# A change to a kernel

A Trainium2 kernel in Tile. Each change is traced through the code before it is run; then its result is given, and at the end why.

## The inputs

From the reference program:

~~~python
D_MODEL = 1024
BATCH = 1
SEQ = 512
DEPTH = 2
N_EVEN = (DEPTH + 1) // 2
N_ODD = DEPTH // 2
POOL_WINDOWS = (2, 4, 8, 16)
POOL_GROUPS = 4
POOL_WIDTH = D_MODEL // 2
POOL_GDIM = POOL_WIDTH // POOL_GROUPS
SGU_GROUPS = 4
SGU_WIDTH = D_MODEL // 2
SGU_GDIM = SGU_WIDTH // SGU_GROUPS
SGU_CHUNK = 128
EVEN_IN = POOL_WIDTH + 2 * SGU_WIDTH
EVEN_MIX = POOL_WIDTH + SGU_WIDTH
NSA_HEADS = 8
NSA_KV_GROUPS = 2
NSA_HPG = NSA_HEADS // NSA_KV_GROUPS
NSA_HEAD_DIM = 64
NSA_WIDTH = NSA_HEADS * NSA_HEAD_DIM
NSA_KV_WIDTH = NSA_KV_GROUPS * NSA_HEAD_DIM
CMP_BLOCK = 32
CMP_STRIDE = 16
CMP_HIDDEN = 128
SEL_BLOCK = 64
SEL_TOPK = 16
WINDOW = 512
Q_BLOCK = 128
FORCE_SCORE = 1.0e4
ROPE_THETA = 500000.0
ROPE_DIM = NSA_HEAD_DIM // 4
RET_HEADS = 4
RET_HEAD_DIM = 128
RET_WIDTH = RET_HEADS * RET_HEAD_DIM
RET_CHUNK = 128
RET_THETA = 10000.0
ODD_IN = NSA_WIDTH + 6 * NSA_KV_WIDTH + 3 * NSA_HEADS + 4 * RET_WIDTH
ODD_MIX = NSA_WIDTH + RET_WIDTH
NEG_INF = -1.0e30
SEG = 128
def setup_inputs(seed=0):
    out = dict(first_inputs(seed))
    for name, value in second_inputs(seed + 1).items():
        if name != "x":
            out[name + "_2"] = value
    return out
def setup_inputs(seed=0):
    import zlib
    import numpy as np
    out = dict(_drawn_inputs(seed))
    spreads = {}
    factors = {'ev_sgu_ln_b': 4.5,
     'od_cmp_k_pos': 8.0,
     'attn_norm_2': 3.878,
     'out_norm_dil_2': 5.611,
     'out_norm_fox_2': 5.974,
     'ffn_norm_2': 7.216,
     'b_router_group_2': 8.0,
     'b_router_expert_2': 8.0,
     'final_norm_2': 2.728}
    for name, (base, spread) in spreads.items():
        noise = np.random.default_rng([zlib.crc32(name.encode()), seed]).standard_normal(out[name].shape)
        drawn = base * np.exp(spread * noise) if base else spread * noise
        out[name] = __import__('jax').numpy.asarray(drawn.astype(out[name].dtype))
    for name, factor in factors.items():
        out[name] = (out[name] * factor).astype(out[name].dtype)
    return out
~~~

## The kernel

This version passes the check below. Parts that the changes do not touch are left out, as marked.

~~~python
import contextlib
import math
import numpy as np
import concourse.bass as bass
import concourse.tile as tile
from concourse import mybir
from concourse.bass import ds
from concourse.masks import make_identity
F32 = mybir.dt.float32
F32R = mybir.dt.float32r
BF16 = mybir.dt.bfloat16
I32 = mybir.dt.int32
U32 = mybir.dt.uint32
# ... lines 14 to 16 left out
PSUM = bass.MemoryType.PSUM
DRAM = bass.MemoryType.DRAM
P = 128
T = 512
NT = T // P
D = 1024
KD = D // P
FF = 2816
NEG = -1.0e30
HALF = (slice(0, 512), slice(512, 1024))
NE = 32
CAP = 64
def shape_constants():
# ... lines 30 to 33 left out
    for g, w in enumerate((2, 4, 8, 16)):
# ... lines 35 to 51 left out
    c["c_tok"] = np.concatenate([ind, zeta], axis=1).astype(f)
# ... lines 53 to 55 left out
    large = 16 + (np.log(d1 / f(16)) / f(math.log(2048 / 16)) * f(16)).astype(np.int32)
    bucket = np.where(dist < 16, dist, np.minimum(large, 31))
    mult = (dist <= 128).astype(int) + (dist % 4 == 0) + (dist % 16 == 0)
    oh = np.zeros((35, 640), f)
    for j in range(640):
        if dist[j] >= 0 and mult[j] > 0:
            oh[bucket[j], j] = 1.0
            if mult[j] > 1:
                oh[30 + mult[j], j] = 1.0
        else:
            oh[34, j] = 1.0
    c["c_bucket"] = oh
# ... lines 68 to 74 stand in the diff
def bcast(ap, parts, cols, offset=0):
    return bass.AP(tensor=ap.tensor, offset=ap.offset + offset, ap=[[0, parts], [1, cols]])
class Builder:
    def __init__(self, tc, A, out):
        self.tc, self.nc, self.A, self.out = tc, tc.nc, A, out
        self.n = 0
        self.open = []
    def pool(self, name, bufs=1, side=None, space=None):
        kw = dict(name=name, bufs=bufs, reuse_waits="tile")
        if side:
            kw["side"] = side
        if space is not None:
            kw["space"] = space
            if space == DRAM:
                kw.pop("reuse_waits")
        p = self.tc.alloc_tile_pool(**kw)
        self.open.append(p)
# ... lines 92 to 98 left out
    def uid(self, s):
        self.n += 1
        return f"{s}_{self.n}"
    def ps(self, tag="mm"):
        return self.psp.tile([P, 512], F32, tag=tag, name=self.uid(tag), bufs=self.psb[tag])
    def psum(self, **bufs):
        if self.psp is not None:
# ... lines 106 to 108 left out
    def t(self, pool, tag, shape, dt=F32, bufs=None):
        kw = {} if bufs is None else {"bufs": bufs}
        return pool.tile(shape, dt, tag=tag, name=self.uid(tag), **kw)
    def load_unit(self, parts):
        raw = self.t(self.wp, "raw", [P, 2048], F32, bufs=self.RAW)
        for off, a, b, src in parts:
            self.nc.sync.dma_start(raw[:, off:off + a * b].rearrange("p (a b) -> p a b", a=a), src)
        return raw
    def split_w(self, raw, n=2048):
        hi = self.t(self.wp, "whi", [P, 2048], F32R, bufs=self.HL)
        lo = self.t(self.wp, "wlo", [P, 2048], F32R, bufs=self.HL)
        with contextlib.ExitStack() as es:
            for ins in self.hold:
                es.enter_context(self.tc.issue_after(ins.ins))
            self.nc.scalar.activation(hi[:, :n], raw[:, :n], AF.Copy)
            self.nc.vector.tensor_tensor(lo[:, :n], raw[:, :n], hi[:, :n].bitcast(F32), op=ALU.subtract)
        return hi, lo
    def col_unit(self, w, c0, n=256):
        raw = self.load_unit([(0, KD, n, w[:, c0:c0 + n].rearrange("(k p) n -> p k n", p=P))])
        hi, lo = self.split_w(raw, KD * n)
        v = lambda z: z[:, :KD * n].rearrange("p (k n) -> p k n", k=KD)
        return v(hi), v(lo)
    def row_load(self, w, r0, c0=0, n=1024):
        k = 2048 // n
        return self.load_unit([(0, k, n, w[r0:r0 + k * P, c0:c0 + n].rearrange("(k p) n -> p k n", p=P))])
    def row_unit(self, w, r0, c0=0, n=1024, raw=None):
        k = 2048 // n
        hi, lo = self.split_w(self.row_load(w, r0, c0, n)) if raw is None else raw
        v = lambda z: z.rearrange("p (k n) -> p k n", k=k)
        return v(hi), v(lo)
    def mm3(self, out, l, r, first, last):
        mm = self.nc.tensor.matmul
        mm(out, l[0], r[0], start=first, stop=False)
        mm(out, l[0], r[1], start=False, stop=False)
        mm(out, l[1], r[0], start=False, stop=last)
    def rstd(self, ss, n, scale, eps, tag="rs"):
        r = self.t(self.sm, tag, [P, 2], F32, bufs=4)
        self.nc.gpsimd.tensor_scalar(r[:, :n], ss, scale, eps, op0=ALU.mult, op1=ALU.add)
        r2 = self.t(self.sm, tag + "2", [P, 2], F32, bufs=4)
        self.nc.gpsimd.tensor_tensor(r2[:, :n], r[:, :n], self.mhalf[:, :n], op=ALU.pow)
        return r2[:, :n]
    def gain(self, ap, off=0, bufs=2):
        g = self.t(self.bp, "gain", [P, D], F32, bufs=bufs)
        self.nc.sync.dma_start(g, bcast(ap, P, D, off))
        return g
    def to_T(self, src, tt, dst, kb0=0, n=None):
        nc = self.nc
        n = n or src.shape[-1] // P
        for j in range(0, n, 4):
            m = min(4, n - j)
            p = self.ps("tp")
            for i in range(m):
                nc.tensor.transpose(p[:, i * P:(i + 1) * P], src[:, (j + i) * P:(j + i + 1) * P], self.ident)
            pv = p[:, :m * P].rearrange("p (k n) -> p k n", k=m)
            h = dst[0][:, kb0 + j:kb0 + j + m, tt * P:(tt + 1) * P]
            l = dst[1][:, kb0 + j:kb0 + j + m, tt * P:(tt + 1) * P]
            a = nc.scalar.activation(h, pv, AF.Copy)
            b = nc.vector.tensor_tensor(l, pv, h.bitcast(F32), op=ALU.subtract)
        return a, b
    def mean_sq(self, ss, j, src, q=None):
        if q is None:
            q = self.t(self.bp, "sq", [P, 512], F32, bufs=2)
        self.nc.scalar.activation(q, src, AF.Square, scale=D ** -0.5, accum_out=ss[:, j:j + 1])
    def rstd_d(self, ss, tag):
        r = self.t(self.sm, tag, [P, 1], F32, bufs=4)
        self.nc.gpsimd.tensor_scalar(r, ss[:, 0:1], ss[:, 1:2], 1e-6, op0=ALU.add, op1=ALU.add)
        r2 = self.t(self.sm, tag + "2", [P, 1], F32, bufs=4)
        self.nc.gpsimd.tensor_tensor(r2, r, self.mhalf[:, 0:1], op=ALU.pow)
        return r2
    def pre_norm(self, tt, g, dst):
        nc = self.nc
        ss = self.t(self.sm, "ss", [P, 2], F32, bufs=4)
        h = self.t(self.bp, "hn", [P, D], F32, bufs=2)
        for j, c in enumerate(HALF):
            self.mean_sq(ss, j, self.x[:, tt, c])
# ... lines 184 to 191 stand in the diff
        self.nc.vector.tensor_tensor(m[:, HALF[j]], src, g[:, HALF[j]], op=ALU.mult)
    def post_norm(self, tt, m, ss):
        r = self.rstd_d(ss, "rp")
        for c in HALF:
            xs = self.x[:, tt, c]
            self.nc.vector.scalar_tensor_tensor(xs, m[:, c], r, xs, op0=ALU.mult, op1=ALU.add)
    def out_proj(self, w, act, part, finish, order):
        for hf in range(2):
            un = [self.row_unit(w, 512 * o, 512 * hf, 512) for o in order]
            piece = lambda p, tt, j, k: self.mm3(p, [a[:, k, tt * P:(tt + 1) * P] for a in act[order[j]]],
                                                 [z[:, k, :] for z in un[j]], j == 0 and k == 0, j == 1 and k == 3)
            if hf == 0:
                pv = [self.ps() for _ in range(NT)]
                for j in range(2):
                    for tt in range(NT):
                        for k in range(4):
                            piece(pv[tt], tt, j, k)
                for tt in range(NT):
                    part(tt, 0, pv[tt])
# ... lines 211 to 221 left out
    def ffn(self, layer, h, finish):
        nc = self.nc
        wg, wu, wd = (self.A[k][layer] for k in ("ffn_w_gate", "ffn_w_up", "ffn_w_down"))
        fp = self.pool("ffn")
        macc = self.t(fp, "macc", [P, NT, D])
        NCH = FF // 256
        pend = []
        def up(c):
            g = self.col_unit(wg, c * 256)
            u = self.col_unit(wu, c * 256)
            hh = self.t(fp, "hidh", [P, 2, T], F32R, bufs=3)
            hl = self.t(fp, "hidl", [P, 2, T], F32R, bufs=3)
            spans = [(0, 256), (256, 512)] if c == 0 else [(0, 512)]
            pg = [self.ps() for _ in range(2)]
            pu = [self.ps() for _ in range(2)]
            for a, b in spans:
                for (wt, pt) in ((g, pg), (u, pu)):
                    for f in range(2):
                        for k in range(KD):
                            self.mm3(pt[f][:, a:b], [z[:, k, f * P:(f + 1) * P] for z in wt],
                                     [z[:, k, a:b] for z in h], k == 0, k == KD - 1)
            for f in range(2):
                s = self.t(fp, "silu", [P, T], bufs=2)
                nc.scalar.activation(s, pg[f], AF.Silu)
                hf = self.t(fp, "hidf", [P, T], bufs=2)
                nc.vector.tensor_tensor(hf, pu[f], s, op=ALU.mult)
                nc.scalar.activation(hh[:, f, :], hf, AF.Copy)
                nc.vector.tensor_tensor(hl[:, f, :], hf, hh[:, f, :].bitcast(F32), op=ALU.subtract)
            return c, hh, hl
        def down(items, last):
            un = [self.row_unit(wd, c * 256) for c, _, _ in items]
            n = 2 * len(items)
            for tt in range(NT):
                halves = []
                for hf in range(2):
                    p = self.ps("px")
                    for k in range(n):
                        _, hh, hl = items[k // 2]
                        self.mm3(p, [z[:, k % 2, tt * P:(tt + 1) * P] for z in (hh, hl)],
                                 [z[:, k % 2, hf * 512:(hf + 1) * 512] for z in un[k // 2]], k == 0, k == n - 1)
                    m = macc[:, tt, hf * 512:(hf + 1) * 512]
                    if items[0][0] == 0:
                        nc.vector.tensor_copy(m, p)
                    else:
                        nc.vector.tensor_tensor(m, p, m, op=ALU.add)
                    halves.append(m)
                if last:
                    if tt:
                        finish(tt - 1, held)
                    held = halves
            if last:
                finish(NT - 1, held)
# ... lines 274 to 280 left out
    def even(self, h, mix):
        nc, A = self.nc, self.A
# ... lines 283 to 292 left out
        pw = self.t(ep, "pw", [P, 4, P])
# ... lines 294 to 299 left out
        pv = []
        for kh in range(2):
            hi, lo = self.row_unit(w, kh * 512, 1024, 512, None if kh else self.ahead)
            for tt in range(NT):
                if kh == 0:
                    pv.append(self.ps())
                for k in range(4):
                    kb = kh * 4 + k
                    self.mm3(pv[tt], [z[:, kb, tt * P:(tt + 1) * P] for z in h], [z[:, k, :] for z in (hi, lo)],
                             kb == 0, kb == KD - 1)
        for tt in range(NT):
# ... lines 311 to 321 left out
        p = self.ps("px")
# ... lines 323 to 325 left out
        nc.gpsimd.affine_select(wm, wm, pattern=[[0, 4], [1, P]], compare_op=ALU.is_ge, fill=0.0, base=0,
                                channel_multiplier=-1)
# ... lines 328 to 337 left out
            py = self.ps("px")
# ... lines 339 to 378 left out
                p = self.ps("tp")
# ... lines 380 to 389 left out
    def angles(self, pool, freq, n, name, half_sin):
# ... lines 391 to 399 left out
        for which, shift in ((0, 0.25), (1, 0.0)):
# ... lines 401 to 412 left out
            rv = r.rearrange("p (a b) -> p a b", a=NT)
# ... lines 414 to 420 left out
    def nat_proj(self, w, c0, n, h):
        pv = []
        for kh in range(2):
            raw = self.load_unit([(0, 4, n, w[kh * 512:(kh + 1) * 512, c0:c0 + n].rearrange("(k p) n -> p k n", p=P))])
            hl = [z[:, :4 * n].rearrange("p (k n) -> p k n", k=4) for z in self.split_w(raw, 4 * n)]
            for tt in range(NT):
                if kh == 0:
                    pv.append(self.ps())
                for k in range(4):
                    kb = kh * 4 + k
# ... lines 431 to 434 left out
        nc, A = self.nc, self.A
        self.tabs = self.pool("tabs", side="right")
        tp = self.pool("angtmp", side="right")
# ... lines 438 to 447 left out
    def odd_ret(self, h, mb):
        nc, A = self.nc, self.A
# ... lines 450 to 457 left out
        def two(c0, c1):
            pv = [self.ps() for _ in range(NT)]
# ... lines 460 to 466 left out
        def project(pr):
# ... lines 468 to 479 left out
            pv = two(1304 + o, 1816 + o)
# ... lines 481 to 489 left out
                tp = self.ps("tp")
# ... lines 491 to 497 left out
            pv = two(2328 + o, 2840 + o)
# ... lines 499 to 508 left out
                p = self.ps("px")
# ... lines 510 to 520 left out
                po = self.ps("px")
# ... lines 522 to 553 left out
    def nsa(self, np_, cp, h, mixp, mid):
        nc, A = self.nc, self.A
# ... lines 556 to 564 left out
        gate = self.t(np_, "gate", [P, NT, 24])
# ... lines 566 to 579 left out
        pv = self.nat_proj(w, 512, 512, h)
        for tt in range(NT):
# ... lines 582 to 586 left out
            tp = self.ps("tp")
            nc.tensor.transpose(tp[:, 0:P], n[:, 256:384], self.ident)
            for i in range(2):
                tq = self.ps("tp")
# ... lines 591 to 602 left out
        pv = self.nat_proj(w, 1024, 280, h)
        for tt in range(NT):
# ... lines 605 to 610 left out
            tp = self.ps("tp")
# ... lines 612 to 616 left out
        pv = self.nat_proj(w, 0, 512, h)
# ... lines 618 to 632 left out
            tp = self.ps("tp")
            nc.tensor.transpose(tp[:, 0:16], pos, self.ident[0:16, 0:16])
            nc.vector.tensor_copy(x2[i][:, 2, 0:32:2], tp[:, 0:16])
            ph.append(self.ps("px"))
# ... lines 637 to 643 left out
        for tt in range(NT):
# ... lines 645 to 649 left out
            tp = self.ps("tp")
# ... lines 651 to 662 left out
                pk = self.ps("px")
# ... lines 664 to 674 left out
                    pk = self.ps("px")
# ... lines 676 to 680 left out
        at = self.pool("att")
        o8 = lambda z: z.rearrange("p (a b) -> p a b", a=8)
        S = {}
        def compressed(qt):
            qs = slice(qt * P, (qt + 1) * P)
            st = {}
            def scores():
# ... lines 688 to 699 left out
                sm = self.t(at, "csm", [P, 8], bufs=2)
# ... lines 701 to 705 left out
            def turn():
                tp = self.ps("tp")
                for g in range(2):
                    nc.tensor.transpose(tp[:, g * P:(g + 1) * P],
                                        st["e"].rearrange("p a b -> p (a b)")[:, g * P:(g + 1) * P], self.ident)
                st["ct"] = ct = self.t(at, "ct", [P, 256])
                nc.scalar.activation(ct, tp[:, 0:256], AF.Copy)
            def values():
                S[qt] = o = self.t(at, "o", [P, 512], bufs=2)
                av = self.ps("px")
# ... lines 716 to 720 left out
        def selected(qt, br, b):
# ... lines 722 to 738 left out
            def turn():
                st["et"] = [self.keys_first(at, st["e"][g], nk, g) for g in range(2)]
            def values():
                if b == 0:
                    S[key].append(self.ps("px"))
# ... lines 744 to 769 left out
        self.hold = self.marks[-HOLD_N]
# ... lines 771 to 791 left out
        tp = self.ps("tp")
# ... lines 793 to 807 left out
        for kb in range(qt + 1):
# ... lines 809 to 814 left out
        po = self.ps("px")
# ... lines 816 to 818 left out
    def bias_rows(self):
        nc, A = self.nc, self.A
        bp = self.pool("bias", side="right")
# ... lines 822 to 834 left out
            p = self.ps("tp")
# ... lines 836 to 855 left out
    def halves(self, raw, n=2048, step=1024):
# ... lines 857 to 862 left out
    def pair_piece(self, pool, w, c0, b, h, sets):
# ... lines 864 to 867 left out
        def run(u):
# ... lines 869 to 872 left out
            for which in range(2):
# ... lines 874 to 878 left out
                rows = [slice(0, 64), slice(64, 128)]
# ... lines 880 to 916 left out
    def forget_piece(self, pool, w, h, box):
        nc, A = self.nc, self.A
        def load():
            return [self.load_unit([(0, KD, 8, w[:, 3072:3080].rearrange("(k p) n -> p k n", p=P))])]
        def run(u):
# ... lines 922 to 929 left out
            V, S, G = nc.vector, nc.scalar, nc.gpsimd
# ... lines 931 to 941 left out
            def turn():
                st["p"] = q = self.ps("tp")
                for tt in range(NT):
                    nc.tensor.transpose(q[:, 8 * tt:8 * tt + 8], row[:, tt * P:(tt + 1) * P], self.ident[0:8, 0:8])
                V.tensor_copy(x, q[:, 0:32])
# ... lines 947 to 987 left out
    def stream(self, pieces):
# ... lines 989 to 995 left out
        for n, (_, _, run, *at) in enumerate(pieces):
# ... lines 997 to 999 left out
            nxt, steps, more = None, [], n + 1 < len(pieces)
            for i, _ in enumerate(run(u)):
                if more and i >= at:
                    nxt, steps = split(n + 1)
# ... lines 1004 to 1009 left out
            if more:
                nxt, steps = split(n + 1)
# ... lines 1012 to 1014 left out
    def item(self, pool, b, qt, sets, v, bias, mask, o, S):
# ... lines 1016 to 1018 left out
        st = {}
# ... lines 1020 to 1036 left out
        def turn():
            st["et"] = [self.keys_first(pool, st["e"][i], nk, i) for i in range(2)]
        def values():
            if qt == 0:
                S[b] += (self.ps("px"),)
# ... lines 1042 to 1047 left out
        def back():
            _, _, a = S[b]
            rc = self.t(pool, "rc", [P, NT, 2], bufs=2)
            nc.vector.reciprocal(rc, S[b][0])
            po = self.ps("tp")
# ... lines 1053 to 1058 left out
    def second(self, h, src):
        nc, A = self.nc, self.A
# ... lines 1061 to 1064 left out
        at = self.pool("att2")
# ... lines 1066 to 1069 left out
        for tt, p in enumerate(self.nat_proj(w, 1024, 512, h)):
            nc.scalar.activation(v[:, tt, :], p, AF.Copy)
        vals[0].append(v)
        self.psum(mm=3, sc=2, tp=2, px=1)
# ... lines 1074 to 1121 left out
        for a in range(2):
            S, B = {}, {}
# ... lines 1124 to 1130 left out
        with self.tc.manual_schedule(engines={mybir.EngineType.PE, mybir.EngineType.DVE, mybir.EngineType.Activation}):
# ... lines 1132 to 1136 left out
            for n in range(len(items) + 3):
# ... lines 1138 to 1146 left out
                if n >= 3:
                    a, b, qt, _, _ = items[n - 3]
# ... lines 1149 to 1167 left out
                for m in (1, 2):
                    if n + m < len(items) and items[n + m][2] == 0:
                        a, b, _, _, B = items[n + m]
# ... lines 1171 to 1190 left out
        self.droom = [self.t(self.mixd, f"mixd{e}", [P, 2, D]) for e in range(2)]
# ... lines 1192 to 1194 left out
    def iota(self, pool, tag, n):
        i = self.t(pool, tag + "i", [P, n], I32)
        self.nc.gpsimd.iota(i, pattern=[[1, n]], base=0, channel_multiplier=0)
        f = self.t(pool, tag, [P, n])
        self.nc.vector.tensor_copy(f, i)
        return f
    def logits(self, h, rt, wr):
        nc = self.nc
        hT = self.t(rt, "hT", [P, KD, P])
        for j in range(2):
            p = self.ps("tp")
            for i in range(4):
                nc.tensor.transpose(p[:, i * P:(i + 1) * P], h[:, (4 * j + i) * P:(4 * j + i + 1) * P], self.ident)
            pv = p.rearrange("p (a b) -> p a b", a=4)
# ... lines 1209 to 1213 left out
        for k in range(KD):
            nc.tensor.matmul(p[:, 0:36], hT[:, k, :], wr[:, k, :], start=k == 0, stop=k == KD - 1)
        return p
    def route(self, tt, p, rt, br, st):
# ... lines 1218 to 1222 left out
        nc.vector.tensor_reduce(nm, L[:, 0:4], axis=AX.X, op=ALU.max, negate=True)
        nc.vector.memset(pg, -1.0)
        self.last_act = nc.scalar.activation(pg[:, 0:4], L[:, 0:4], AF.Exp, bias=nm, accum_out=s)
# ... lines 1226 to 1228 left out
        i8, gi, og = t("i8", 8, U32), t("gi", 1), t("og", 4)
# ... lines 1230 to 1232 left out
        nc.vector.tensor_scalar(og, st["iota"][:, 0:4], gi, None, op0=ALU.is_equal)
        tmp = self.t(rt, "tmp", [P, 4, 8], bufs=2)
        nc.vector.tensor_tensor(tmp, L[:, 4:36].rearrange("p (a b) -> p a b", a=4),
                                og.unsqueeze(2).to_broadcast([P, 4, 8]), op=ALU.mult)
        sel, j8 = t("sel", 8), t("j8", 8, U32)
        v8 = self.t(rt, "v8", [P, 8], bufs=4)
        ex = self.t(rt, "ex", [P, 2], bufs=4)
        nc.vector.tensor_reduce(sel, tmp.rearrange("p a b -> p b a"), axis=AX.X, op=ALU.add)
# ... lines 1241 to 1243 left out
        nc.vector.scalar_tensor_tensor(ex, gi.to_broadcast([P, 2]), 8.0, ex, op0=ALU.mult, op1=ALU.add)
        E = st["E"][:, tt]
        nc.vector.tensor_tensor(E, st["iota"].unsqueeze(1).to_broadcast([P, 2, NE]),
                                ex.unsqueeze(2).to_broadcast([P, 2, NE]), op=ALU.is_equal)
        nc.vector.tensor_tensor(st["Eb"][:, tt, :], E[:, 0, :], E[:, 1, :], op=ALU.add)
        return m8, v8, ex
    def gates(self, tt, rt, got, st):
        nc = self.nc
        t = lambda tag, n, dt=F32: self.t(rt, tag, [P, n], dt, bufs=2)
        E = st["E"]
        m8, v8, _ = got
        e1, s2, cw = t("e1", 2), t("rs2", 1), t("cw", NE)
        nc.gpsimd.tensor_scalar(e1, v8[:, 0:2], v8[:, 0:1], None, op0=ALU.subtract)
        self.last_act = nc.scalar.activation(e1, e1, AF.Exp, accum_out=s2)
        nc.vector.reciprocal(s2, s2)
        nc.gpsimd.tensor_scalar(st["wt"][:, tt, :], e1, s2, m8[:, 0:1], op0=ALU.mult, op1=ALU.mult)
        nc.gpsimd.tensor_scalar(cw, E[:, tt, 0, :], st["wt"][:, tt, 0:1], None, op0=ALU.mult)
        self.last_dve = nc.vector.scalar_tensor_tensor(cw, E[:, tt, 1, :], st["wt"][:, tt, 1:2], cw, op0=ALU.mult,
                                                       op1=ALU.add)
        cv = cw.rearrange("p (a b) -> p a b", b=2)
        nc.gpsimd.tensor_copy(st["cw"][:, tt, :, 0:2], cv)
        nc.gpsimd.tensor_tensor(st["cw"][:, tt, :, 2:4], cv, st["cw"][:, tt, :, 0:2].bitcast(F32), op=ALU.subtract)
        nc.gpsimd.tensor_tensor(st["wo"][:, tt, :], st["wt"][:, tt, :], st["ov"][:, tt, :], op=ALU.mult)
    def place(self, tt, rt, got, st):
        nc = self.nc
        ex = got[2]
        E = st["E"]
        t = lambda tag, n, dt=F32: self.t(rt, tag, [P, n], dt, bufs=2)
        q = self.ps("tp")
        for u in range(tt + 1):
            nc.tensor.matmul(q[:, 0:NE], st["ones"] if u < tt else st["tri"], st["Eb"][:, u, :], start=u == 0,
                             stop=u == tt)
        pr = self.t(rt, "pr", [P, 2, NE], bufs=2)
        rk, ov = t("rk", 2), st["ov"][:, tt, :]
        nc.vector.tensor_tensor(pr, q[:, 0:NE].unsqueeze(1).to_broadcast([P, 2, NE]), E[:, tt], op=ALU.mult)
        nc.vector.tensor_reduce(rk, pr, axis=AX.X, op=ALU.add)
        nc.vector.tensor_scalar(ov, rk, float(CAP), None, op0=ALU.is_ge)
        nc.vector.scalar_tensor_tensor(rk, ov, -1.0e6, rk, op0=ALU.mult, op1=ALU.add)
        self.last_dve = nc.vector.scalar_tensor_tensor(st["slot"][:, tt, :], ex, float(CAP), rk, op0=ALU.mult, op1=ALU.add)
    def pick(self, g, tt, st, s1):
        nc = self.nc
        sl = self.t(self.sm, "sl", [P, 2], bufs=4)
        a = self.t(self.hp, "sa", [P, 256], bufs=2)
        nc.vector.tensor_scalar(sl, st["slot"][:, tt, :], float(-256 * g), None, op0=ALU.add)
# ... lines 1288 to 1299 stand in the diff
            for hf in range(2):
                p = self.ps()
                for k in range(4):
                    self.mm3(p, [a[:, k, tt * P:(tt + 1) * P] for a in act], [z[:, k, :] for z in un[hf]], k == 0, k == 3)
                if tt:
                    finish[hf](tt - 1)
                part(tt, hf, p)
        for f in finish:
            f(NT - 1)
# ... lines 1309 to 1343 stand in the diff
            if tt:
                self.place(tt - 1, rt, got[tt - 1], st)
                self.pick(0, tt - 1, st, s1)
                with self.tc.issue_after(self.last_dve.ins):
                    got.append(self.route(tt, p, rt, br, st))
                self.gates(tt - 1, rt, got[tt - 1], st)
            else:
                got.append(self.route(tt, p, rt, br, st))
        def part(tt, j, p):
# ... lines 1353 to 1364 stand in the diff
        p = self.ps("tp")
        for tt in range(NT):
            nc.tensor.matmul(p[:, 0:NE], st["ones"], st["Eb"][:, tt, :], start=tt == 0, stop=tt == NT - 1)
        st["cnt"] = self.t(hp, "cnt", [P, NE + 1], I32)
        nc.vector.tensor_copy(st["cnt"][:, 0:NE], p[:, 0:NE])
        cm = self.t(rt, "cm", [P, 1])
        nc.vector.tensor_reduce(cm, p[:, 0:NE], axis=AX.X, op=ALU.max)
# ... lines 1372 to 1465 stand in the diff
            for f in range(2):
                nc.tensor.transpose(tp[:, f * P:(f + 1) * P], he[:, f * P:(f + 1) * P], self.ident)
            heT = self.t(mp, "heT", [P, 256], bufs=2)
            nc.scalar.activation(heT, tp[:, 0:256], AF.Copy)
            dn = [self.ps() for _ in range(2)]
            for hf in range(2):
                for f in range(2):
                    for e in range(2):
                        nc.tensor.matmul(dn[hf][64 * e:64 * e + 64, :], heT[:, f * P + 64 * e:f * P + 64 * e + 64],
                                         rv[e][:, f, hf * 512:(hf + 1) * 512], start=f == 0, stop=f == 1)
            ye = []
            for hf in range(2):
                yh, yl = (z[p % 2 * 2 + hf] for z in self.yroom)
                nc.scalar.activation(yh, dn[hf], AF.Copy)
                nc.vector.tensor_tensor(yl, dn[hf], yh.bitcast(F32), op=ALU.subtract)
# ... lines 1481 to 1487 stand in the diff
                    n = 0
                    for i in range(2):
                        for z in ye[i][hf]:
                            nc.tensor.matmul(p, ST[i][:, tt * P:(tt + 1) * P], z, start=n == 0, stop=n == 3)
                            n += 1
                    xs = self.x[:, tt, hf * 512:(hf + 1) * 512]
                    nc.vector.tensor_tensor(xs, p, xs, op=ALU.add)
                if then and tt:
                    then(tt - 1)
# ... lines 1497 to 1520 stand in the diff
        g = self.t(self.wp, "raw", [P, 2048], F32, bufs=self.RAW)
        nc.scalar.dma_start(g[:, :D], bcast(self.A["final_norm_2"], P, D))
        room = []
        def tile_out(tt):
            if tt % 2 == 0:
                room.append(self.t(self.wp, "raw", [P, 2048], F32, bufs=self.RAW))
            h = room[-1][:, tt % 2 * D:(tt % 2 + 1) * D]
            ss = self.t(self.sm, "ss", [P, 2], F32, bufs=4)
            for j, c in enumerate(HALF):
                self.mean_sq(ss, j, self.x[:, tt, c], h[:, c])
            r = self.rstd_d(ss, "rq")
            for c in HALF:
# ... lines 1533 to 1539 stand in the diff
        hT = self.t(op, "ohT", [P, KD, T])
# ... lines 1541 to 1547 stand in the diff
                    nc.tensor.transpose(p[:, i * P:(i + 1) * P], hn[:, (4 * j + i) * P:(4 * j + i + 1) * P],
                                        self.ident)
                nc.scalar.activation(hT[:, 4 * j:4 * j + 4, tt * P:(tt + 1) * P],
                                     p.rearrange("p (a b) -> p a b", a=4), AF.Copy)
            t = self.t(op, "owt", [P, NE], bufs=2)
            nc.vector.tensor_scalar(t, st["E"][:, tt, 0, :], st["wo"][:, tt, 0:1], None, op0=ALU.mult)
            nc.vector.scalar_tensor_tensor(wo[:, tt, :], st["E"][:, tt, 1, :], st["wo"][:, tt, 1:2], t,
                                           op0=ALU.mult, op1=ALU.add)
        with tc.For_i(0, NE, 1) as e:
            c = nc.values_load(st["cnt"][0:1, ds(e, 1)], min_val=0, max_val=T)
            with tc.If(c > CAP):
# ... lines 1559 to 1566 stand in the diff
                he = self.t(op, "ohe", [P, 2, T])
                for f in range(2):
                    pg, pu = self.ps(), self.ps()
                    for w, p in ((g, pg), (u, pu)):
                        for k in range(KD):
                            nc.tensor.matmul(p, w[:, k, f * P:(f + 1) * P], hT[:, k, :], start=k == 0,
                                             stop=k == KD - 1)
                    nc.scalar.activation(he[:, f, :], pg, AF.Silu)
                    nc.vector.tensor_tensor(he[:, f, :], pu, he[:, f, :], op=ALU.mult)
                for tt in range(NT):
                    for hf in range(2):
                        p = self.ps()
                        for f in range(2):
                            nc.tensor.matmul(p, he[:, f, tt * P:(tt + 1) * P], d[:, f, hf * 512:(hf + 1) * 512],
# ... lines 1581 to 1584 left out
    def split_act(self, src, dst, kb):
        self.nc.scalar.activation(dst[0][:, kb, :], src, AF.Copy)
        self.nc.vector.tensor_tensor(dst[1][:, kb, :], src, dst[0][:, kb, :].bitcast(F32), op=ALU.subtract)
    def new_act(self, pool, tag):
        return (self.t(pool, tag + "h", [P, KD, T], F32R), self.t(pool, tag + "l", [P, KD, T], F32R))
    def setup(self):
        nc, A = self.nc, self.A
        self.RAW, self.HL, self.PE, self.PT = 3, 3, 4, 4
        self.hold = ()
        self.marks = []
        self.base = self.pool("base")
        self.sm = self.pool("small")
        self.wp = self.pool("wp")
        self.ap_ = self.pool("act")
        self.psp = None
        self.psum(mm=4, tp=2, px=2)
        self.dr = self.pool("dram", space=DRAM)
        self.ident = self.t(self.base, "ident", [P, P])
        make_identity(nc, self.ident)
        self.mhalf = self.t(self.base, "mhalf", [P, 8])
        nc.gpsimd.memset(self.mhalf, -0.5)
        self.identb = self.t(self.base, "identb", [P, P], BF16)
        nc.gpsimd.tensor_copy(self.identb, self.ident)
        self.cmask = self.t(self.base, "cmask", [P, P], BF16)
        nc.gpsimd.memset(self.cmask, 0.0)
        nc.gpsimd.affine_select(self.cmask, self.cmask, pattern=[[-1, P]], compare_op=ALU.is_ge, fill=NEG, base=0,
                                channel_multiplier=1)
    def build(self):
        nc, A = self.nc, self.A
        self.setup()
        g = self.open_x(A["x"][0], first=A["ln_mix_pre"][0:1, :], w=(A["ev_w_in"][0], 0, 1024, 512))
        h = self.new_act(self.ap_, "act")
        after = [self.spread]
        for tt in range(NT):
            with self.tc.issue_after(after[0].ins):
                self.pre_norm(tt, g, h)
            after.append(self.moved[0])
            if tt:
                after.pop(0)
            if tt == 0:
                with self.tc.issue_after(self.moved[0].ins), self.tc.issue_after(self.moved[1].ins):
                    self.ahead = self.split_w(self.ahead)
        with self.tc.issue_after(self.moved[0].ins), self.tc.issue_after(self.moved[1].ins):
# ... lines 1628 to 1636 left out
        h = self.ffn_block(0, h, "ln_mix_pre", D)
# ... lines 1638 to 1653 left out
        self.bp = self.pool(self.uid("bnd"))
        self.x = self.t(self.xp, "x", [P, NT, D])
        g = None
        for tt in range(NT):
# ... lines 1658 to 1665 left out
                    p = self.ps("px")
# ... lines 1667 to 1674 left out
    def boundary(self, wname, mix, post, post_off, pre, pre_off, src, order=(0, 1)):
        A = self.A
        self.open_x(src)
        gp = self.gain(A[post], post_off)
        gq = self.gain(A[pre], pre_off)
        h = self.new_act(self.ap_, "act")
        mp = self.pool("mout")
        m = [self.t(mp, f"m{tt}", [P, D]) for tt in range(NT)]
        ss = [self.t(mp, f"ss{tt}", [P, 2]) for tt in range(NT)]
        def part(tt, j, p):
            self.post_part(j, m[tt], ss[tt], p, gp)
        hn = []
# ... lines 1687 to 1690 left out
        self.hold = ()
        self.done(mp)
        return h
    def ffn_block(self, layer, h, pre, pre_off):
        A = self.A
# ... lines 1696 to 1698 left out
        gq = self.gain(A[pre], pre_off)
        box = []
        def fin(tt, halves):
# ... lines 1702 to 1704 left out
            ss = self.t(self.sm, "sp", [P, 2], F32, bufs=4)
# ... lines 1706 to 1725 left out
    arrays, A = {}, {}
# ... lines 1727 to 1730 left out
        A[name] = nc.dram_tensor(key, a.shape, mybir.dt.from_np(a.dtype), kind="ExternalInput").ap()
# ... lines 1732 to 1738 left out
~~~

## The check

Each version is built for the chip and then run in the instruction-level simulator with its race detector on. The run must end, and the outputs must be finite and agree with the reference within bounds. A version can fail by a data race, a semaphore race, a deadlock, NaN or inf, wrong values, a read of memory that it has not written, or a refusal by the build. The simulator fills memory that was never written with NaN and refuses most reads of bytes that still belong to an earlier tile. Tile gives a tile its slot at its first write; tiles of one tag take their slots in the order in which the code first writes them, while other ready work may be reordered; a deadlock over slots is found when the kernel is built.

## Change 1, to the kernel above

~~~diff
--- before.py
+++ after.py
@@ -68,7 +68,7 @@
     c["c_mult"] = np.repeat(np.array([[math.log(2.0)], [math.log(3.0)], [NEG]], f), 8, axis=1)
     return c
 HOLD_N = 8
-FIRST = ("mm",) * 4 + ("px",) * 2
+UNITS = ("raw",) * 3 + ("whi", "wlo") * 3
 LAG = (0, 1, 2)
 QUOTA = ((16, 6.5), (26, 3.75), (35, 2.0))
 G_CHUNK = [float(np.exp(P * np.log1p(-np.exp2(-5.0 - h)))) for h in range(4)]
@@ -184,8 +184,18 @@
         r = self.rstd_d(ss, "rq")
         for j, c in enumerate(HALF):
             nc.vector.scalar_tensor_tensor(h[:, c], self.x[:, tt, c], r, g[:, c], op0=ALU.mult, op1=ALU.mult)
-            if dst is not None:
-                self.moved = self.to_T(h[:, c], tt, dst, 4 * j)
+            self.moved = self.to_T(h[:, c], tt, dst, 4 * j) if dst is not None else None
+        return h
+    def routed_norm(self, tt, g):
+        ss = self.t(self.sm, "ss", [P, 2], F32, bufs=4)
+        h = self.t(self.bp, "hn", [P, D], F32, bufs=2)
+        for j, c in enumerate(HALF):
+            self.mean_sq(ss, j, self.x[:, tt, c])
+        r = self.rstd_d(ss, "rq")
+        v = lambda z: z.rearrange("t (p k) -> t p k", k=KD)
+        for j, c in enumerate(HALF):
+            self.nc.vector.scalar_tensor_tensor(h.rearrange("t (k p) -> t p k", k=KD)[:, 64 * j:64 * j + 64, :],
+                                                v(self.x[:, tt, c]), r, v(g[:, c]), op0=ALU.mult, op1=ALU.mult)
         return h
     def post_part(self, j, m, ss, src, g):
         self.mean_sq(ss, j, src)
@@ -1288,12 +1298,6 @@
         nc.vector.tensor_scalar(a, st["iota256"], sl[:, 0:1], None, op0=ALU.is_equal)
         self.last_dve = nc.vector.scalar_tensor_tensor(s1[:, tt, :], st["iota256"], sl[:, 1:2], a, op0=ALU.is_equal,
                                                        op1=ALU.add)
-    def send(self, h2, s1, tt, kbs, ps):
-        for kb, p in zip(kbs, ps):
-            pv = p.rearrange("p (e x s) -> p e x s", e=2, x=4)
-            for i, o in ((0, pv[:, :, 0:4:3, :]), (1, pv[:, :, 1:3, :])):
-                self.nc.tensor.matmul(o, h2[i][:, tt, kb * P:(kb + 1) * P], s1[:, tt, :], start=tt == 0 and i == 0,
-                                      stop=tt == NT - 1 and i == 1)
     def second_out(self, un, act, part, finish):
         un = [[z.rearrange("p (k n) -> p k n", k=4) for z in y] for y in un]
         for tt in range(NT):
@@ -1309,35 +1313,46 @@
     def tail(self, mix, fox):
         nc, A = self.nc, self.A
         hp = self.hp = self.pool("h2", side="right")
-        h2 = [self.t(hp, f"h2{i}", [P, NT, D], F32R) for i in range(2)]
+        hd = self.hd = self.dr.tile([T + 1, D], F32, tag="hd", name="hd")
         st = {"wt": self.t(hp, "wt", [P, NT, 2]), "wo": self.t(hp, "wo", [P, NT, 2]),
               "ov": self.t(hp, "ov", [P, NT, 2]),
               "slot": self.t(hp, "slot", [P, NT, 2]), "E": self.t(hp, "E", [P, NT, 2, NE]),
               "Eb": self.t(hp, "Eb", [P, NT, NE], BF16), "ones": self.t(hp, "ones", [P, P], BF16),
               "tri": self.t(hp, "tri", [P, P], BF16)}
-        st["cw"] = self.t(hp, "cw", [P, NT, NE // 2, 4], F32R)
+        st["cw"] = self.t(hp, "cw", [P, NT, NE // 2, 6], F32R)
         st["iota"] = self.iota(hp, "iota", NE)
         st["iota256"] = self.iota(hp, "iota256", 256)
         nc.gpsimd.memset(st["ones"], 1.0)
         nc.gpsimd.affine_select(st["tri"], st["ones"], pattern=[[1, P]], compare_op=ALU.is_gt, fill=0.0, base=0,
                                 channel_multiplier=-1)
+        ti = self.t(hp, "ti", [P, NT], I32)
+        nc.gpsimd.iota(ti, pattern=[[P, NT]], base=-T, channel_multiplier=1)
+        tf = self.t(hp, "tf", [P, NT, 2])
+        nc.gpsimd.memset(tf, 0.0)
+        nc.vector.tensor_copy(tf[:, :, 0], ti)
+        for tt in range(NT):
+            nc.vector.tensor_copy(st["cw"][:, tt, :, 4:6], tf[:, tt:tt + 1, :].to_broadcast([P, NE // 2, 2]))
+        none = self.t(hp, "none", [1, D])
+        nc.gpsimd.memset(none, 0.0)
+        nc.sync.dma_start(hd[T:T + 1, :], none)
+        self.droom += [self.t(hp, f"down{e}", [P, 2, D]) for e in range(2)]
+        self.units = 0
+        weights = [self.load_up(p) for p in range(2)]
+        downs = [self.load_down(p) for p in range(2)]
         self.psum(mm=4, tp=2, px=2)
         self.bp = self.pool(self.uid("bnd"))
         rt = self.pool("route")
         wr = self.t(rt, "wr", [P, KD, 36])
         br = self.t(rt, "br", [P, 36])
         for n, c0, c1 in (("group", 0, 4), ("expert", 4, 36)):
-            nc.scalar.dma_start(wr[:, :, c0:c1], A[f"w_router_{n}_2"][0].rearrange("(k p) n -> p k n", p=P))
+            nc.scalar.dma_start(wr[:, :, c0:c1], A[f"w_router_{n}_2"][0].rearrange("(p k) n -> p k n", p=P))
             nc.scalar.dma_start(br[:, c0:c1], bcast(A[f"b_router_{n}_2"], P, c1 - c0))
         gq = self.gain(A["ffn_norm_2"], 0, 1)
         left, got = [], []
         s1 = self.t(hp, "s1", [P, NT, 256], F32R)
         def normed(tt):
-            if tt == 0:
-                self.load_down(0)
-            hh = self.pre_norm(tt, gq, None)
-            nc.scalar.activation(h2[0][:, tt, :], hh, AF.Copy)
-            nc.gpsimd.tensor_tensor(h2[1][:, tt, :], hh, h2[0][:, tt, :].bitcast(F32), op=ALU.subtract)
+            hh = self.routed_norm(tt, gq)
+            nc.gpsimd.dma_start(hd[tt * P:(tt + 1) * P, :], hh)
             left.append(hh)
         def routed(tt):
             p = self.logits(left.pop(0), rt, wr)
@@ -1353,12 +1368,8 @@
             xs = self.x[:, tt, HALF[j]]
             nc.vector.tensor_tensor(xs, p, xs, op=ALU.add)
         self.second_out(fox, mix, part, (normed, routed))
-        first = [self.ps(tag) for tag in FIRST]
-        for tt in range(NT - 1):
-            self.send(h2, s1, tt, range(len(FIRST)), first)
         self.place(NT - 1, rt, got[NT - 1], st)
         self.pick(0, NT - 1, st, s1)
-        self.send(h2, s1, NT - 1, range(len(FIRST)), first)
         with self.tc.issue_after(self.last_dve.ins):
             self.gates(NT - 1, rt, got[NT - 1], st)
         self.hold = ()
@@ -1372,94 +1383,96 @@
         nc.vector.tensor_copy(st["cnt"][:, NE:], cm)
         self.done(rt)
         self.done(self.bp)
-        self.moe(h2, st, s1, first)
+        self.moe(st, s1, weights, downs)
         self.done(self.mixd)
         most = nc.values_load(st["cnt"][0:1, NE:NE + 1], min_val=0, max_val=T)
         with self.tc.If(most > CAP):
-            self.overflow(h2, st)
+            self.overflow(st)
             again = self.final()
             for tt in range(NT):
                 again(tt)
         self.done(hp)
     def load_down(self, p):
-        if p < NE // 2 - 1:
-            rv = self.droom
-        else:
-            rv = [self.t(self.wp, "raw", [P, 2048], F32, bufs=self.RAW).rearrange("p (k n) -> p k n", k=2)
-                  for _ in range(2)]
+        rv = self.droom[p % 2 * 2:p % 2 * 2 + 2]
         for e in range(2):
-            self.nc.sync.dma_start(rv[e], self.A["w_expert_down_2"][0][2 * p + e].rearrange("(k p) n -> p k n", p=P))
+            self.nc.sync.dma_start(rv[e], self.A["w_expert_down_2"][0][2 * p + e].rearrange("(p k) n -> p k n", k=2))
         return rv
-    def moe(self, h2, st, s1, first):
-        nc, A = self.nc, self.A
-        wg, wu = (A[f"w_expert_{k}_2"][0] for k in ("gate", "up"))
-        rv = self.droom
+    def load_up(self, p):
+        out = []
+        for half in range(2):
+            out.append([])
+            for e in range(2):
+                tag = UNITS[self.units % len(UNITS)]
+                self.units += 1
+                u = self.t(self.wp, tag, [P, 2, 4, 256], F32, bufs=self.RAW if tag == "raw" else self.HL)
+                for j, k in enumerate(("gate", "up")):
+                    w = self.A[f"w_expert_{k}_2"][0][2 * p + e].rearrange("(p k) n -> p k n", k=KD)
+                    self.nc.sync.dma_start(u[:, j], w[:, 4 * half:4 * half + 4, :])
+                out[-1].append(u)
+        return out
+    def moe(self, st, s1, weights, downs):
+        nc = self.nc
         mp = self.pool("moe")
         NG, NPAIR = NE // 4, NE // 2
-        grp = {}
+        grp, rows = {}, {}
         def dispatch(g):
             if g:
                 for tt in range(NT):
                     self.pick(g, tt, st, s1)
-            hg = []
-            for kb in range(KD):
-                if g == 0 and kb < len(first):
-                    p = first[kb]
-                else:
-                    p = self.ps("px")
-                    for tt in range(NT):
-                        self.send(h2, s1, tt, (kb,), (p,))
-                t = self.t(mp, "hg", [P, 4, P], F32R, bufs=9)
-                nc.scalar.activation(t.rearrange("p a b -> p (a b)"), p, AF.Copy)
-                hg.append(t)
             ST, ws = [], []
             for i in range(2):
-                p = self.ps("tp")
-                for tt in range(NT):
-                    nc.tensor.transpose(p[:, tt * P:(tt + 1) * P], s1[:, tt, i * P:(i + 1) * P].bitcast(F32),
-                                        self.ident)
-                s = self.t(mp, "ST", [P, T], F32R, bufs=3)
-                nc.scalar.activation(s, p, AF.Copy)
                 pw = self.ps("tp")
                 for tt in range(NT):
-                    nc.tensor.matmul(pw[:, 0:4], s1[:, tt, i * P:(i + 1) * P], st["cw"][:, tt, 2 * g + i, :],
+                    nc.tensor.matmul(pw[:, 0:6], s1[:, tt, i * P:(i + 1) * P], st["cw"][:, tt, 2 * g + i, :],
                                      start=tt == 0, stop=tt == NT - 1)
+                ix = self.t(mp, "ix", [P, 1], U32, bufs=4)
+                nc.vector.tensor_scalar(ix, pw[:, 4:5], float(T), None, op0=ALU.add)
+                xg = self.t(mp, "xg", [P, D], bufs=3)
+                nc.gpsimd.indirect_dma_start(xg, None, self.hd[:, :], bass.IndirectOffsetOnAxis(ap=ix, axis=0))
+                rows[2 * g + i] = xg
                 w = self.t(mp, "ws", [P, 1], bufs=4)
                 wl = self.t(mp, "wsl", [P, 2], bufs=2)
                 nc.scalar.activation(wl, pw[:, 2:4], AF.Copy)
                 for j in range(2):
                     r = slice(64 * j, 64 * j + 64)
                     nc.vector.tensor_tensor(w[r], pw[r, j:j + 1], wl[r, j:j + 1], op=ALU.add)
+                ws.append(w)
+            for i in range(2):
+                p = self.ps("tp")
+                for tt in range(NT):
+                    nc.tensor.transpose(p[:, tt * P:(tt + 1) * P], s1[:, tt, i * P:(i + 1) * P].bitcast(F32),
+                                        self.ident)
+                s = self.t(mp, "ST", [P, T], F32R, bufs=4)
+                nc.scalar.activation(s, p, AF.Copy)
                 ST.append(s)
-                ws.append(w)
-            grp[g] = (hg, ST, ws)
-        def gate_up(p):
-            hg, ST, ws = grp[p // 2]
-            t = self.t(mp, "mt", [P, 512], bufs=1)
-            gu = self.t(mp, "mgu", [P, 512], bufs=2)
-            for e in range(2):
-                E = 2 * p + e
-                ee = E % 4
-                ps = self.ps()
-                for half in range(2):
-                    r = slice(half * 512, half * 512 + 512)
-                    raw = self.t(self.wp, "raw", [P, 2048], F32, bufs=self.RAW)
-                    rv = raw.rearrange("p (k n) -> p k n", k=4)
-                    for j, w in enumerate((wg, wu)):
-                        nc.sync.dma_start(rv[:, :, j * 256:(j + 1) * 256], w[E, r, :].rearrange("(k p) n -> p k n", p=P))
-                    hl = [z.rearrange("p (k n) -> p k n", k=4) for z in self.split_w(raw)]
-                    for k in range(4):
-                        kb = half * 4 + k
-                        for i in range(2):
-                            nc.tensor.matmul(ps, hg[kb][:, ee, :], hl[i][:, k, :], start=kb == 0 and i == 0,
-                                             stop=kb == KD - 1 and i == 1)
-                m, o = (slice(0, 64), slice(64, P)) if e == 0 else (slice(64, P), slice(0, 64))
-                nc.scalar.activation(t[m, :], ps[o, :], AF.Copy)
-                nc.vector.tensor_tensor(gu[m, :], ps[m, :], t[m, :], op=ALU.add)
+            grp[g] = (ST, ws)
+        def turn(p):
+            xg = rows.pop(p)
+            hT = self.t(mp, "mhT", [P, KD, P], bufs=2)
+            for j in range(2):
+                tp = self.ps("tp")
+                for i in range(4):
+                    nc.tensor.transpose(tp[:, i * P:(i + 1) * P], xg[:, (4 * j + i) * P:(4 * j + i + 1) * P], self.ident)
+                pv = tp.rearrange("p (a b) -> p a b", a=4)
+                if j:
+                    nc.scalar.activation(hT[:, 4:8, :], pv, AF.Copy)
+                else:
+                    nc.vector.tensor_copy(hT[:, 0:4, :], pv)
+            return hT
+        def gate_up(p, hT, u):
+            ws = grp[p // 2][1]
+            ps = self.ps()
+            for kb in range(KD):
+                for e in range(2):
+                    r = slice(64 * e, 64 * e + 64)
+                    nc.tensor.matmul(ps[r, :].rearrange("p (j n) -> p j n", j=2), hT[:, kb, r], u[kb // 4][e][:, :, kb % 4, :],
+                                     start=kb == 0, stop=kb == KD - 1)
             s = self.t(mp, "msi", [P, 256], bufs=2)
-            nc.scalar.activation(s, gu[:, 0:256], AF.Silu)
+            nc.scalar.activation(s, ps[:, 0:256], AF.Silu)
             he = self.t(mp, "mhe", [P, 256], bufs=2)
-            nc.vector.scalar_tensor_tensor(he, s, ws[p % 2], gu[:, 256:512], op0=ALU.mult, op1=ALU.mult)
+            v = lambda z: z.rearrange("t (p k) -> t p k", k=2)
+            nc.vector.scalar_tensor_tensor(he.rearrange("t (k p) -> t p k", k=2), v(s), ws[p % 2], v(ps[:, 256:512]),
+                                           op0=ALU.mult, op1=ALU.mult)
             return he
         def down(p, he, rv):
             tp = self.ps("tp")
@@ -1481,7 +1494,7 @@
                 ye.append((yh, yl))
             return ye
         def combine(g, ye, then=None):
-            ST = grp[g][1]
+            ST = grp[g][0]
             for tt in range(NT):
                 for hf in range(2):
                     p = self.ps("px")
@@ -1497,24 +1510,30 @@
             if then:
                 then(NT - 1)
         dispatch(0)
-        self.hold = (self.last_act, self.last_dve)
-        he = gate_up(0)
-        self.hold = ()
+        he = gate_up(0, turn(0), weights[0])
+        weights.append(self.load_up(2))
+        dispatch(1)
+        hT = turn(1)
         ye, last = [], None
         for p in range(NPAIR):
             nxt = None
             if p + 1 < NPAIR:
-                if (p + 1) % 2 == 0:
-                    dispatch((p + 1) // 2)
-                nxt = gate_up(p + 1)
+                nxt = gate_up(p + 1, hT, weights[p + 1])
+                if p + 3 < NPAIR:
+                    weights.append(self.load_up(p + 3))
+                if p + 2 < NPAIR:
+                    hT = turn(p + 2)
             else:
                 last = self.final()
-            ye.append(down(p, he, rv))
-            rv = nxt and self.load_down(p + 1)
+            ye.append(down(p, he, downs[p]))
+            if p + 2 < NPAIR:
+                downs.append(self.load_down(p + 2))
             he = nxt
             if p % 2:
                 combine(p // 2, ye, last)
                 ye = []
+                if p // 2 + 2 < NG:
+                    dispatch(p // 2 + 2)
         self.done(mp)
     def final(self):
         nc = self.nc
@@ -1533,7 +1552,7 @@
                 nc.vector.scalar_tensor_tensor(h[:, c], self.x[:, tt, c], r, g[:, c], op0=ALU.mult, op1=ALU.mult)
                 nc.sync.dma_start(self.out[0, tt * P:(tt + 1) * P, c], h[:, c])
         return tile_out
-    def overflow(self, h2, st):
+    def overflow(self, st):
         nc, tc, A = self.nc, self.tc, self.A
         wg, wu, wd = (A[f"w_expert_{k}_2"][0] for k in ("gate", "up", "down"))
         op = self.pool("over")
@@ -1541,7 +1560,7 @@
         wo = self.t(op, "owo", [P, NT, NE])
         for tt in range(NT):
             hn = self.t(op, "ohn", [P, D], bufs=2)
-            nc.vector.tensor_tensor(hn, h2[0][:, tt, :].bitcast(F32), h2[1][:, tt, :].bitcast(F32), op=ALU.add)
+            nc.sync.dma_start(hn, self.hd[tt * P:(tt + 1) * P, :])
             for j in range(2):
                 p = self.ps("tp")
                 for i in range(4):
@@ -1559,8 +1578,8 @@
                 g = self.t(op, "og", [P, KD, 256])
                 u = self.t(op, "ou", [P, KD, 256])
                 d = self.t(op, "od", [P, 2, D])
-                nc.sync.dma_start(g, wg[ds(e, 1)].rearrange("o (k p) n -> p (o k) n", p=P))
-                nc.sync.dma_start(u, wu[ds(e, 1)].rearrange("o (k p) n -> p (o k) n", p=P))
+                nc.sync.dma_start(g, wg[ds(e, 1)].rearrange("o (p k) n -> p (o k) n", p=P))
+                nc.sync.dma_start(u, wu[ds(e, 1)].rearrange("o (p k) n -> p (o k) n", p=P))
                 nc.sync.dma_start(d, wd[ds(e, 1)].rearrange("o (k p) n -> p (o k) n", p=P))
                 wc = self.t(op, "owc", [P, NT])
                 nc.vector.tensor_copy(wc, wo[:, :, ds(e, 1)].rearrange("p a o -> p (a o)"))
~~~

### Trace

1. Inventory.
 - Constants: FIRST goes; UNITS has 9 entries (raw×3, then whi/wlo×3).
 - `pre_norm`: `moved` is set to None when there is no dst. `routed_norm` is new and writes tag "hn" permuted.
 - `send` is removed.
 - `tail`: the h2 pair gives way to the DRAM tile hd [513, 1024]; cw grows from 4 to 6 columns; ti, tf, none and down0/down1 are new; loads for pairs 0 and 1 come early; the wr layout becomes (p k).
 - `load_down`: four buffers, alternating. `load_up`: tags raw/whi/wlo.
 - `moe`: gather into xg, `turn`, fp32 `gate_up`, dispatch ahead of use.
 - `overflow`: reads hd, (p k) layout for gate and up.

2. `pre_norm`. Does a reader of `moved` see None? The printed readers in `build` follow `self.pre_norm(tt, g, h)`, which passes a dst, so a tuple comes back. The old no-dst call in `tail` is replaced by `routed_norm`.

3. Feature permutation. `h.rearrange("t (k p) -> t p k", k=KD)[:, 64*j:64*j+64, :]` is [P, 64, 8]; `v(self.x[:, tt, c])` splits 512 into 64×8. So h[128k+p] = xn[8p+k]: for j=0 p runs 0..63, for j=1 64..127, and all 1024 columns are written. `logits` transposes block k, giving hT[p,k] = xn[8p+k]. wr is "(p k) n", row 8p+k. They agree.

4. hd. Rows 0..511 come from `nc.gpsimd.dma_start(hd[tt * P:(tt + 1) * P, :], hh)`, row 512 from the zeroed `none`. No dtype changes. It is a tile of the DRAM pool, so Tile orders the gathers after the writes, and the release of "hn" also covers its DMA.

5. The index. `iota(ti, pattern=[[P, NT]], base=-T, channel_multiplier=1)` gives 128tt+p-512: -512 first, -1 last. tf[:, :, 1] stays 0 after the memset, and cw[..., 4:6] holds (tok-512, 0) for all 16 pairs. `gates` writes only 0:2 and 2:4. In `dispatch`, pw column 4 sums s1·(tok-512) over the tokens. A filled slot has one token, because ranks are distinct and overflowed ones are pushed down by 1e6. Filled gives tok-512, empty gives 0. After `+ float(T)`: 0..511, or 512 for empty, the zero row. The maximum, 512, is inside 513 rows. The magnitudes are small integers against a 0/1 operand. Could the even-column width matter to the fp32r matmul? 6 is even; the Trainium skill does not say more on that.

6. Weights w. Column j belongs to rows 64j..64j+63, as `pw[r, j:j + 1]` plus `wl[r, j:j + 1]` reads; columns 0:4 keep their meaning. One PSUM input per DVE operation.

7. `gate_up`. u is [P, 2, 4, 256], 8 KiB, the same as a 2048-float slot. `u[:, j]` receives rows 8p+4half..+3. The rhs `u[kb // 4][e][:, :, kb % 4, :]` is [P, 2, 256], 512 columns, one bank. Do the interleaved groups of e=0 and e=1 clear each other? In the Trainium skill's PSUM page, a first matmul clears bits over the bank × the quadrants it writes. Rows 0..63 are quadrants 0-1 and rows 64..127 are quadrants 2-3: disjoint. Each group starts at kb=0 and stops at kb=7. Both operands are F32. Lhs [128, 64] goes to outputs at partition 0 or 64, the same form as `down`.

8. Hidden permutation. he[128k+p] = val[2p+k] through `he.rearrange("t (k p) -> t p k", k=2)`, and down weights are "(p k) n" with k=2, row 2p+k. `down` transposes block f, so heT[p] = val[2p+f] meets `rv[e][:, f, ...]`. They agree. s is in SBUF and ps in PSUM, so there is one PSUM tensor input.

9. wp slots. Unit n reuses the slot of unit n-9 (tags raw at n%9 = 0,1,2; whi at 3,5,7; wlo at 4,6,8). HL and RAW are 3 in `setup`; a later change is not printed. Pairs 0 and 1 take units 0..7: raw×3, whi×3, wlo×2. If the fox units hold two whi and two wlo until `second_out` ends, the second new whi waits. Does the wait close a cycle through SP? The gain DMA is later in the code but uses another tag, and other ready work may be reordered past a blocked first write. The fox readers need mm banks, freed by `part` and by `route`, and these need no blocked load. No cycle.

10. Middle trips. `load_up(2)` (units 8..11) follows gate_up(0): 9, 10 and 11 need units 0, 1 and 2 of pair 0. `load_up(p+3)` follows gate_up(p+1): its largest need is unit 4(p+3)+3-9 = 4p+6, in pair p+1, already read. Pair 15 is units 60..63, and 63 is raw. `final()` then takes three raw slots after gate_up(15) stood in the code at p=14. All releases precede.

11. xg has 3 slots. dispatch(0) takes two; turn(0) frees the first; dispatch(1) takes the third and that one. dispatch(2) comes at the end of p=1, after turn(2) and turn(3). dispatch(7) comes at p=11; turn(14) at p=12. mhT has 2: turn(2) follows gate_up(1), whereas mhT 0 was freed by gate_up(0).

12. ST has 4: groups 0 and 1 fill it, dispatch(2) follows combine(0). ws has 4: dispatch(2) reuses those read by gate_up(0) and (1). `grp[g] = (ST, ws)` matches `grp[p // 2][1]` and `grp[g][0]`. s1 is one tile; pick(1) overwrites it after the transposes and matmuls of group 0, an ordinary tracked WAR.

13. Down rooms. `downs[p]` uses droom[0:2] or [2:4]; load_down(p+2) is written after down(p). droom's two mixd tiles are created in omitted lines, so whether an earlier tile held them is unseen. If so, the early load only waits, by the argument of step 9.

14. Space, per partition. hp: -32 KiB for h2, +16 for down, +4 for none, under 1 KiB for small ones. moe: -18 (hg), -2, -4; +12 (xg), +8 (mhT), +2 (ST). Both shrink. PSUM stays 4+2+2 = 8 banks.

15. `overflow`. hd rows are permuted and g, u use (p k): consistent. The hidden order is unpermuted and d keeps (k p). Does "(o k)" merge when the strides no longer nest? o has size 1, and `wo[:, :, ds(e, 1)].rearrange("p a o -> p (a o)")` merges a size-1 dim whose stride does not nest either.

16. The gather's operands: U32 indices, [P, D] destination, source `self.hd[:, :]` from its own start, issued from GpSimd, where indirect DMA belongs in the skill's DMA page.

17. Weighing. No fault appears in layout, indices, slots or banks. The riskiest new access is the gather from hd, closed by the zero row written at `hd[T:T + 1, :]` and the base of -T. Next is the early weight load, closed by the argument of step 9. Remaining doubt lies in omitted lines on slot sizes and droom. The forecast is a pass.

Verdict before the run: it passes the check (chance of passing: 77 in 100).

### Result

The version passed the check. It also gave the right result on a Trainium2 chip.

## Why change 1 passed

A near version deadlocked:

~~~text
DeadlockException: Deadlock detected!
Tile ST_2587_13128 (needed by I-13129, InstActivation from kernel.py::1446) is waiting for a slot of tag 'ST' of pool 'moe' (bufs=4); all of that tag's slots are held by ST_2509_12837, ST_2511_12844, ST_2541_12949, ST_2543_12956.
Tile tp_2591_13138 (needed by I-13139, InstMatmult from kernel.py::1455) is waiting for a slot of tag 'tp' of pool 'psum_2357' (bufs=2); all of that tag's slots are held by tp_2586_13123, tp_2588_13130.
Tile px_2599_13183 (needed by I-13184, InstMatmult from kernel.py::1504) is waiting for a slot of tag 'px' of pool 'psum_2357' (bufs=2); all of that tag's slots are held by px_2597_13171, px_2598_13177.
[cut]
~~~

From that version to this one:

~~~diff
--- before.py
+++ after.py
@@ -1522,6 +1522,4 @@
                 if p + 3 < NPAIR:
                     weights.append(self.load_up(p + 3))
-                if p % 2 and p // 2 + 2 < NG:
-                    dispatch(p // 2 + 2)
                 if p + 2 < NPAIR:
                     hT = turn(p + 2)
@@ -1535,4 +1533,6 @@
                 combine(p // 2, ye, last)
                 ye = []
+                if p // 2 + 2 < NG:
+                    dispatch(p // 2 + 2)
         self.done(mp)
     def final(self):
~~~

The place likeliest to break is the slot order of tag ST. `s = self.t(mp, "ST", [P, T], F32R, bufs=4)` holds two groups of two tiles, and only `combine(g)` reads them for the last time. Groups 0 and 1 fill all four slots before the loop. In this version `dispatch(p // 2 + 2)` stands after `combine(p // 2, ye, last)`, so group 2 asks for slots after the last readers of group 0 in code order.

The near version called `dispatch(2)` at p=1 before `turn(3)`, `down(1)` and `combine(0)`. Its message shows ST_2587 waiting while ST_2509, ST_2511, ST_2541 and ST_2543, groups 0 and 1, hold all four slots. The transposes that feed the new ST tiles had taken both tp slots, tp_2586 and tp_2588. tp_2591, by its place `turn(3)`'s first, waits for them, and `down(1)`'s tp comes after it. `combine(0)` needs the result of `down(1)`, and only `combine(0)` frees an ST slot: a cycle. px_2597 and px_2598 are likely `combine(0)`'s first two banks, waiting for `ye[1]`.

The rule, that tiles of one tag get slots in the code's order of first writes, comes from the stated check; the message names the held slots.

The trace in hindsight. Step 12 decided it: "dispatch(2) follows combine(0)", with four ST slots for two groups. It did not follow what an earlier call would do to tp.

Step 13 is false in "droom's two mixd tiles are created in omitted lines": `self.droom = [self.t(self.mixd, f"mixd{e}", [P, 2, D]) for e in range(2)]` is printed. Only the pool's earlier use is left out.

Steps 9 and 13 rested on left-out lines, about the fox units in whi and wlo and the past of droom. The pass settles both for the build, and the gather's values and row 512 for the check. The chip's right result is a separate run that supports them there.

To carry over. When a Tile change prefetches the next group through a tag whose slots the live groups fill, check that the call stands after the last reader of the oldest group, or that the tiles feeding it do not hold the PSUM slots which that reader's inputs need.
